# A change to a kernel

A Trainium2 kernel in raw Bass for eight cores. Each change is traced through the code before it is run; then its result is given, and at the end why.

## The reference

~~~python
import math
import jax, jax.numpy as jnp
from jax import lax
import numpy as np
D_MODEL = 2048
BATCH = 8
SEQ = 2048
DEPTH = 1
CHUNK = 64
N_META = 16
E_CONV = D_MODEL // 2
E_SSM = D_MODEL // 2
CONV_WIDTH = 31
SSM_GROUP = 16
SSM_STATE = 64
N_SSM_GROUPS = E_SSM // SSM_GROUP
NORM_EPS = 1e-6
LN_EPS = 1e-5
DT_MIN = 1e-3
DT_MAX = 1e-1
IN_SPLITS = (E_CONV, E_CONV, E_CONV, E_SSM, E_SSM, D_MODEL, D_MODEL)
IN_WIDTH = sum(IN_SPLITS)
kernel_name = "gated_conformer_s5_hybrid_block"
def _rmsnorm(x, gain):
    x32 = x.astype(jnp.float32)
    y = x32 * lax.rsqrt(jnp.mean(x32 * x32, axis=-1, keepdims=True) + NORM_EPS)
    return (y * gain.astype(jnp.float32)).astype(x.dtype)
def _layernorm(x, gain, bias):
    x32 = x.astype(jnp.float32)
    mu = jnp.mean(x32, axis=-1, keepdims=True)
    var = jnp.mean(jnp.square(x32 - mu), axis=-1, keepdims=True)
    y = (x32 - mu) * lax.rsqrt(var + LN_EPS)
    return (y * gain.astype(jnp.float32) + bias.astype(jnp.float32)).astype(x.dtype)
def _split_columns(p):
    idx = np.cumsum(IN_SPLITS)[:-1].tolist()
    return jnp.split(p, idx, axis=-1)
def _conformer_conv(v, g, z, dw_w, dw_b, ln_g, ln_b):
    a = v * jax.nn.sigmoid(g)
    a = lax.conv_general_dilated(
        a, dw_w.astype(a.dtype), window_strides=(1,),
        padding=[(CONV_WIDTH - 1, 0)],
        dimension_numbers=("NWC", "WIO", "NWC"),
        feature_group_count=E_CONV) + dw_b
    a = _layernorm(a, ln_g, ln_b)
    a = jax.nn.silu(a)
    return a * jax.nn.silu(z)
def _s5_scan(u, lam_re, lam_im, log_step, b_re, b_im, c_re, c_im, d_skip):
    bsz, L, _ = u.shape
    u32 = u.astype(jnp.float32).reshape(bsz, L, N_SSM_GROUPS, SSM_GROUP)
    lam = lax.complex(jnp.minimum(lam_re.astype(jnp.float32), -1e-4),
                      lam_im.astype(jnp.float32))
    step = jnp.exp(log_step.astype(jnp.float32))[:, None]
    lam_bar = jnp.exp(lam * step)
    b_mat = lax.complex(b_re.astype(jnp.float32), b_im.astype(jnp.float32))
    b_bar = ((lam_bar - 1.0) / lam)[..., None] * b_mat
    bu = jnp.einsum("gph,blgh->blgp", b_bar, u32.astype(jnp.complex64))
    a = jnp.broadcast_to(lam_bar, bu.shape)
    def combine(left, right):
        a_l, b_l = left
        a_r, b_r = right
        return a_r * a_l, a_r * b_l + b_r
    _, states = lax.associative_scan(combine, (a, bu), axis=1)
    c_mat = lax.complex(c_re.astype(jnp.float32), c_im.astype(jnp.float32))
    y = jnp.real(jnp.einsum("ghp,blgp->blgh", c_mat, states))
    y = y + d_skip.astype(jnp.float32).reshape(N_SSM_GROUPS, SSM_GROUP) * u32
    return y.reshape(bsz, L, E_SSM).astype(u.dtype)
def setup_inputs(seed: int = 0) -> dict:
    key = jax.random.key(seed)
    ks = jax.random.split(key, 24)
    f32 = jnp.float32
    nrm = lambda k, shape, scale: jax.random.normal(k, shape, f32) * scale
    n_idx = jnp.arange(SSM_STATE, dtype=f32)
    lam_re = -0.5 + 0.01 * jax.random.normal(ks[10], (N_SSM_GROUPS, SSM_STATE), f32)
    lam_im = math.pi * n_idx[None, :] + 0.01 * jax.random.normal(ks[11], (N_SSM_GROUPS, SSM_STATE), f32)
    log_step = jax.random.uniform(ks[12], (N_SSM_GROUPS,), f32,
                                  math.log(DT_MIN), math.log(DT_MAX))
    return {
        "x": nrm(ks[0], (BATCH, SEQ, D_MODEL), 1.0),
        "meta": nrm(ks[1], (N_META, D_MODEL), 1.0),
        "norm_g": 1.0 + nrm(ks[2], (D_MODEL,), 0.01),
        "w_in": nrm(ks[3], (D_MODEL, IN_WIDTH), D_MODEL ** -0.5),
        "b_gate": nrm(ks[4], (2 * D_MODEL,), 0.01),
        "dw_w": nrm(ks[5], (CONV_WIDTH, 1, E_CONV), CONV_WIDTH ** -0.5),
        "dw_b": nrm(ks[6], (E_CONV,), 0.01),
        "ln_g": 1.0 + nrm(ks[7], (E_CONV,), 0.01),
        "ln_b": nrm(ks[8], (E_CONV,), 0.01),
        "w_conv": nrm(ks[9], (E_CONV, D_MODEL), E_CONV ** -0.5),
        "lam_re": lam_re,
        "lam_im": lam_im,
        "log_step": log_step,
        "b_re": nrm(ks[13], (N_SSM_GROUPS, SSM_STATE, SSM_GROUP), (2 * SSM_GROUP) ** -0.5),
        "b_im": nrm(ks[14], (N_SSM_GROUPS, SSM_STATE, SSM_GROUP), (2 * SSM_GROUP) ** -0.5),
        "c_re": nrm(ks[15], (N_SSM_GROUPS, SSM_GROUP, SSM_STATE), (2 * SSM_STATE) ** -0.5),
        "c_im": nrm(ks[16], (N_SSM_GROUPS, SSM_GROUP, SSM_STATE), (2 * SSM_STATE) ** -0.5),
        "d_skip": nrm(ks[17], (E_SSM,), 1.0),
        "w_glu": nrm(ks[18], (E_SSM, E_SSM), E_SSM ** -0.5),
        "b_glu": nrm(ks[19], (E_SSM,), 0.01),
        "w_ssm": nrm(ks[20], (E_SSM, D_MODEL), E_SSM ** -0.5),
        "w_out": nrm(ks[21], (D_MODEL, D_MODEL), D_MODEL ** -0.5),
        "final_g": 1.0 + nrm(ks[22], (D_MODEL,), 0.01),
    }
def reference(x, meta, norm_g, w_in, b_gate, dw_w, dw_b, ln_g, ln_b, w_conv,
              lam_re, lam_im, log_step, b_re, b_im, c_re, c_im, d_skip,
              w_glu, b_glu, w_ssm, w_out, final_g):
    bsz = x.shape[0]
    h = jnp.concatenate(
        [jnp.broadcast_to(meta[None].astype(x.dtype), (bsz, N_META, D_MODEL)), x], axis=1)
    for _ in range(DEPTH):
        xn = _rmsnorm(h, norm_g)
        proj = jnp.einsum("bld,de->ble", xn, w_in)
        v_c, g_c, z_c, u_s, z_s, gl_c, gl_s = _split_columns(proj)
        y_c = _conformer_conv(v_c, g_c, z_c, dw_w, dw_b, ln_g, ln_b)
        y_s = _s5_scan(u_s, lam_re, lam_im, log_step, b_re, b_im, c_re, c_im, d_skip)
        y_s = jax.nn.gelu(y_s)
        y_s = y_s * jax.nn.sigmoid(jnp.einsum("ble,ef->blf", y_s, w_glu) + b_glu)
        y_s = y_s * jax.nn.silu(z_s)
        gate_c = jax.nn.sigmoid(gl_c + b_gate[:D_MODEL])
        gate_s = jax.nn.sigmoid(gl_s + b_gate[D_MODEL:])
        merged = (gate_c * jnp.einsum("ble,ed->bld", y_c, w_conv)
                  + gate_s * jnp.einsum("ble,ed->bld", y_s, w_ssm))
        h = h + jnp.einsum("bld,de->ble", merged, w_out)
    out = _rmsnorm(h, final_g)
    return out[:, N_META:, :]
~~~

## The kernel

This version passes the check below. Parts that the changes do not touch are left out, as marked.

~~~python
import heapq
import math
from contextlib import ExitStack
import numpy as np
import concourse.bass as bass
import concourse.mybir as mybir
from concourse.bass_utils import run_bass_kernel_spmd
F32 = mybir.dt.float32
BF16 = mybir.dt.bfloat16
AF = mybir.ActivationFunctionType
ALU = mybir.AluOpType
D = 2048
# ... lines 13 to 16 left out
E = 1024
# ... lines 18 to 22 left out
LN_EPS = 1e-5
# ... lines 24 to 31 left out
NPC = _o
# ... lines 33 to 35 left out
class Buf:
    __slots__ = ("ivs", "ov", "lw", "rd", "psum", "before")
    registry = {}
    def __init__(self, *ivs, psum=False):
        self.ivs, self.psum, self.lw, self.rd, self.before = ivs, psum, [], [], None
        self.ov = [self]
        seen = {id(self)}
        for (r, lo, hi) in ivs:
            lst = Buf.registry.setdefault(r, [])
            for (l2, h2, o) in lst:
                if l2 < hi and lo < h2 and id(o) not in seen:
                    seen.add(id(o))
                    self.ov.append(o)
                    o.ov.append(self)
            lst.append((lo, hi, self))
# ... lines 51 to 53 left out
class Sched:
# ... lines 55 to 57 left out
        self.src = {}
        self.slack = self.vslack = 0.0
        self.order = {e: [] for e in self.ENG}
    def op(self, eng, fns, dur, reads=(), writes=(), prio=50, dsrc=None, nbytes=0, margin=0.0, after=(),
           tab=None, parts=()):
        o = Op()
        o.eng, o.dur, o.prio, o.dsrc, o.nbytes, o.margin = eng, dur, prio, dsrc, nbytes, margin
        o.fns = fns if isinstance(fns, list) else [fns]
        o.seq, o.tab = len(self.ops), tab
        o.slack = self.slack if eng == "pe" else self.vslack if eng == "dve" else 0.0
        deps = {}
        for b in reads:
            for v in b.ov:
                for p in v.lw:
                    deps[p.seq] = p
                if v.psum:
                    for p in v.rd:
                        if p.eng != eng:
                            deps[p.seq] = p
        for b in writes:
            for v in b.ov:
                for p in v.lw:
                    deps[p.seq] = p
                for p in v.rd:
                    deps[p.seq] = p
        for b in parts:
            if b.before is None or b.rd:
                b.before = {p.seq: p for v in b.ov for p in v.lw + v.rd}
                b.lw, b.rd = [], []
            else:
                for v in b.ov:
                    if v is not b:
                        b.before.update((p.seq, p) for p in v.lw + v.rd)
            deps.update(b.before)
        for p in after:
            deps[p.seq] = p
        for b in reads:
            b.rd.append(o)
        for b in writes:
            b.lw, b.rd, b.before = [o], [], None
        for b in parts:
            b.lw.append(o)
        o.deps = [p for p in deps.values() if p is not o]
        self.ops.append(o)
        return o
# ... lines 103 to 256 left out
    def resolve(self, sems):
        self.esrc = {e: Src(sems(e)) for e in self.ENG if e != "sp"}
# ... lines 259 to 261 left out
        for _, o in self.log:
# ... lines 263 to 278 left out
            for s, (v, p) in sorted(need.items(), key=lambda kv: -kv[1][1].seq):
                if kn.get(s, 0) >= v:
                    continue
                waits.append((s.sem, v))
# ... lines 283 to 299 left out
            self.prog[e].append((waits, o, sig))
    def emit(self, name, eng):
        for waits, o, sig in self.prog[name]:
# ... lines 303 to 305 left out
            for i, fn in enumerate(o.fns):
# ... lines 307 to 309 left out
def build():
    nc = bass.Bass("TRN2", target_bir_lowering=False)
    Buf.registry = {}
    S = Sched()
    def din(name, shape):
        return nc.dram_tensor(name, list(shape), F32, kind="ExternalInput").ap()
# ... lines 316 to 326 left out
    out = nc.dram_tensor("out", [SEQ, D], F32, kind="ExternalOutput").ap()
    def scratch(name, shape):
        return nc.dram_tensor(name, list(shape), BF16).ap()
    u_scr = scratch("u_scr", [8, 8, 128, NC])
    a_scr = scratch("a_scr", [8, 8, 128, NC + 2])
    y_scr = scratch("y_scr", [8, 8, 128, NR])
    c_scr = scratch("c_scr", [8, 8, 128, NR])
    z_scr = scratch("z_scr", [16, 128, SEQ])
    k_scr = scratch("k_scr", [8, 8, 16, 240])
    m_scr = scratch("m_scr", [16, 128, 1024])
# ... lines 337 to 342 stand in the diff
            return es.enter_context(nc.sbuf_tensor(name, [128, cols], dt))
        XM = sb("XM", 16 * L, BF16)
        CY = sb("CY", 32768, BF16)
        WS = sb("WS", 16384, BF16)
        ST = sb("ST", 22320, BF16)
        SM = sb("SM", 768, F32)
        ident = sb("ident", 128, BF16)
        ones_b = sb("ones_b", 128, BF16)
        REG = {"XM": XM, "CY": CY, "WS": WS, "ST": ST, "SM": SM}
        ps2 = [es.enter_context(nc.psum_tensor(f"ps{i}", [128, 1024], F32)) for i in range(4)]
        ps = [ps2[j // 2][:, (j % 2) * 512:(j % 2 + 1) * 512] for j in range(8)]
        psB = [Buf(psum=True) for _ in range(8)]
        def sems(name):
            return es.enter_context(nc.semaphore("s_" + name))
        def view(region, lo, nbytes, dt=BF16):
            ap = REG[region][:, lo // 2:(lo + nbytes) // 2] if region != "SM" else REG[region][:, lo // 4:(lo + nbytes) // 4]
            if region != "SM" and dt is F32:
                ap = ap.bitcast(F32)
            return ap
        def tile(region, lo, nbytes, dt=BF16):
            return view(region, lo, nbytes, dt), Buf((region, lo, lo + nbytes))
        def act(out_, in_, func, bias=0.0, scale=1.0, accum=None, n=512, reads=(), writes=(), **kw):
            kw["tab"] = {AF.Sqrt: "sqrt", AF.Exp: "exp", AF.Ln: "exp", AF.Sin: "silu", AF.Tanh: "silu", AF.Silu: "silu",
                         AF.Sigmoid: "sigmoid", AF.Gelu_apprx_tanh: "gelu"}.get(func)
            if accum is None:
                f = lambda e: e.activation(out=out_, in_=in_, func=func, bias=bias, scale=scale)
            else:
                f = lambda e: e.activation(out=out_, in_=in_, func=func, bias=bias, scale=scale, accum_out=accum)
            return S.op("act", f, 0.22 + n / 1200.0, reads, writes, **kw)
        def tt(out_, in0, in1, op, n=512, rate=0.96, reads=(), writes=(), eng="dve", **kw):
            d = 0.15 + n / (rate * 1000.0) if eng == "dve" else 0.3 + n * 2.2e-3
            return S.op(eng, lambda e: e.tensor_tensor(out=out_, in0=in0, in1=in1, op=op), d, reads, writes, **kw)
# ... lines 375 to 381 left out
        def stt(out_, in0, scalar, in1, op0, op1, n=512, reads=(), writes=(), **kw):
            return S.op("dve", lambda e: e.scalar_tensor_tensor(out=out_, in0=in0, scalar=scalar, in1=in1, op0=op0,
                                                                op1=op1), 0.15 + n / 960.0, reads, writes, **kw)
# ... lines 385 to 390 left out
        def mms(lst, n, reads, writes, **kw):
            def mk(a):
                if len(a) == 5:
                    return lambda e: e.matmul(a[0], a[1], a[2], start=a[3], stop=a[4])
                return lambda e: e.matmul(a[0], a[1], a[2], start=a[3], stop=a[4], tile_position=a[5])
            return S.op("pe", [mk(a) for a in lst], len(lst) * max(n / 2400.0 + 0.003, 0.11), reads, writes, **kw)
        def transposes(lst, reads, writes, **kw):
            def mk(a):
                return lambda e: e.transpose(a[0], a[1], a[2])
            return S.op("pe", [mk(a) for a in lst], len(lst) * 0.117, reads, writes, **kw)
        def dma(q, pairs, src, nbytes, reads=(), writes=(), packets=0, store=False, **kw):
            def mk(o, i):
                return lambda e: e.dma_start(out=o, in_=i, allow_slow_non_contiguous=True)
            op = S.op(q, [mk(o, i) for o, i in pairs], (0.45 if q == "sp" else 0.55) * len(pairs), reads, writes,
                      dsrc=src, nbytes=nbytes, **kw)
            pk = packets or 128
            size = nbytes / pk
            op.weight = max(15.0, (0.0394 if q == "pool" else 0.0388) * size if size > 700 else 28.0 if size > 400 else 15.0)
            op.work = pk * op.weight / 16000.0
            op.store = store
            return op
# ... lines 412 to 417 left out
        CB = Buf()
        iota_t, iotaB = smt(258)
        mask16, maskB = smt(16)
        jp, jpB = tile("ST", 0, 512, F32)
        jf, jfB = tile("ST", 512, 512, F32)
        jg, jgB = tile("ST", 1024, 512, F32)
# ... lines 424 to 429 left out
        PAR = {}
        psm, psmB = smt(NPC)
# ... lines 432 to 457 left out
        pieces = [tile("ST", o_piece + i * PIECE, PIECE) for i in range(NPIECE)]
        piece_n = [0]
        cpiece = [tile("ST", o_piece + i * PCB, PCB) for i in range(NPC_)]
# ... lines 461 to 464 left out
        cpiece += [tile("ST", o_x + i * PCB, PCB) for i in range(16)]
# ... lines 466 to 477 left out
        Lre, LreB = tile("ST", o_pw, 64 * POWN * 4, F32)
        Lim, LimB = tile("ST", o_pw + 64 * POWN * 4, 64 * POWN * 4, F32)
        wsl = [tile("WS", i * 4096, 4096) for i in range(8)]
        def wload(slot, src_ap, prio, n=2048, k=16, **kw):
# ... lines 482 to 499 left out
        def proj(wv, wB, lc, rhs, n, xb, bank, prio=P_MAIN, nk=16, halves=2):
# ... lines 501 to 511 left out
            return tile("ST", lo, 4 * n, F32)
# ... lines 513 to 531 left out
        ts(mk1, mk0, MAGIC, MAGIC, ALU.add, ALU.subtract, n=16, reads=(mk0B,), writes=(mk1B,), prio=P5)
        tt(mask16, mk0, mk1, ALU.is_equal, n=16, reads=(mk0B, mk1B), writes=(maskB,), prio=P5)
        s5p, s5pB = tile("ST", o_t + 512, 768, F32)
# ... lines 535 to 559 left out
            MG, MGB = tile("ST", o_y + 2560, 4352, F32)
            kt, ktB = tile("ST", o_c, 4 * POWN, F32)
# ... lines 562 to 593 left out
        CHB = 16 * NC * 4
# ... lines 595 to 599 left out
        rst = [tile("ST", o_y + i * 4 * NC, 4 * NC, F32) for i in range(2)]
        assert o_sq + CHB // 2 + 24 * NC <= 65536
        ones_f, onesfB = tile("ST", o_t, 512, F32)
# ... lines 603 to 616 left out
        sqB = [[Buf(("CY", o_sq + q * (CHB // 4) + i * (CHB // 8), o_sq + q * (CHB // 4) + (i + 1) * (CHB // 8)))
                for i in range(2)] for q in range(2)]
        def x_chunk(j):
# ... lines 620 to 642 left out
            r_, rB = rst[j % 2]
# ... lines 644 to 650 left out
        act(wrm, hpi, AF.Ln, n=1, reads=(hpiB,), writes=(wrmB,), prio=0)
# ... lines 652 to 670 left out
        ths = [tile("ST", o_th + i * 4 * NC, 4 * NC, F32) for i in range(3)]
# ... lines 672 to 674 left out
        def wnext(i, prio, ahead=None):
# ... lines 676 to 679 left out
        def vg_tile(m, j, wg, wgB, wv, wvB, halves=2):
# ... lines 681 to 689 left out
            pi, pt, pB = chunk_piece()
# ... lines 691 to 694 left out
        def unit(tile_, m, slabs):
            ws, done = [], []
            def mk(j):
                def f():
                    if j == 0:
                        ws.extend(v for i, prio, ahead in slabs for v in wnext(i, prio, ahead)[:2])
                    done.append(tile_(m, j, *ws))
                    if j == 7:
                        units.append(done)
                return f
# ... lines 705 to 707 left out
        def u_tile(m, j, wv, wB, halves=2):
# ... lines 709 to 711 left out
            pi, pt, pB = chunk_piece()
# ... lines 713 to 721 left out
        for _, j, i in order:
# ... lines 723 to 747 left out
        KSs = [tile("ST", o_k + i * 960, 960) for i in range(2)]
        Y2 = [tile("ST", o_y + i * 4096, 4096) for i in range(2)]
# ... lines 750 to 757 left out
        def s5_mats(m):
# ... lines 759 to 766 left out
            bc, bcB = bcp[m % 2]
# ... lines 768 to 780 left out
            for q in range(2):
                g0 = 8 * m + 4 * q
                for dst, dB, k0, nk, a1, a1B, a2, a2B, op in (
                        (C4, CB_, 0, 9, c1, bcB, c2, bcB, ALU.subtract), (W4, WtB, 9, 8, q1, q1B, q4, q4B, ALU.add)):
# ... lines 785 to 794 left out
                    tt(dst[:, 4 * q:4 * q + 4, :, :], p1, p2, op, n=n, reads=(prd[0][1], prd[1][1]), parts=(dB,),
# ... lines 796 to 798 left out
            transposes([(pT[:, g * 128:(g + 1) * 128], Wt[:, g * 128:(g + 1) * 128], ident[:, :]) for g in range(8)],
                       (WtB, CB), (psB[bk],), prio=P5B)
            p3 = pT.rearrange("p (g s) -> p g s", g=8)
            V3 = V.rearrange("p (g s) -> p g s", g=8)
            Vs3 = Vs.rearrange("p (g s) -> p g s", g=8)
            cp("act", V3, p3, n=1024, reads=(psB[bk],), writes=(VB,), prio=P5B)
            cp("act", Vs3[:, :, 0:64], p3[:, :, 64:128], n=512, reads=(psB[bk],), parts=(VsB,), prio=P5B)
            act(Vs3[:, :, 64:128], p3[:, :, 0:64], AF.Copy, scale=-1.0, n=512, reads=(psB[bk],), parts=(VsB,), prio=P5B)
            C3 = C.rearrange("p (g c) -> p g c", g=8)
            C16 = C3[:, :, 16:144]
            Cs3 = Cs.rearrange("p (g c) -> p g c", g=8)
            cp("act", Cs3[0:64], C16[64:128], n=1024, reads=(CB_,), parts=(CsB,), prio=P5B)
            act(Cs3[64:128], C16[0:64], AF.Copy, scale=-1.0, n=1024, reads=(CB_,), parts=(CsB,), prio=P5B)
            bk = side_bank()
            W3 = Wt.rearrange("p (g c) -> p g c", g=8)
            mms([(ps[bk][32 * q:32 * q + 32, xx * 128:(xx + 1) * 128], W3[:, xx * 4 + q, 96:128],
                  C3[:, xx * 4 + q, 0:128], True, True, (0, 32 * q)) for xx in range(2) for q in range(4)], 128,
                (WtB, CB_), (psB[bk],), prio=P5B)
            pk = ps[bk][:, 0:256].rearrange("p (x c) -> p x c", x=2)
            for xx in range(2):
                stt(KS3[:, xx, 112:128], mask16, PAR["dsk"][:, 2 * m + xx:2 * m + xx + 1], pk[:, xx, 0:16], ALU.mult,
                    ALU.add, n=16, reads=(maskB, psmB, psB[bk]), parts=(KSB,), prio=P5B)
            cp("dve", KS3[:, :, 128:240], pk[:, :, 16:128], n=224, reads=(psB[bk],), parts=(KSB,), prio=P5B)
            kB = Buf()
            kd = k_scr[m].rearrange("(x q) h c -> q h x c", x=2)
            dma("sp", [(kd[q], KS3[32 * q + 16:32 * q + 32, :, :]) for q in range(4)], f"ks{m % 2}", 64 * 960, (KSB,), (kB,),
                prio=P5B, packets=128, store=True)
            Lo3 = Lo.rearrange("p (g c) -> p g c", g=8)
            kr = k_scr[m].rearrange("g h c -> h g c")
            dma("sp", [(Lo3[16 * j:16 * j + 16, :, :], kr[:, :, 112 - 16 * j:240 - 16 * j]) for j in range(8)],
                f"lo{m % 2}", 128 * 2048, (kB,), (LoB,), prio=P5B, packets=1024)
        def s5_block(m):
            Q = MATS[m % 2]
            (V, VB), (Vs, VsB), (C, CB_), (Cs, CsB), (Lo, LoB) = Q["V"], Q["Vs"], Q["C"], Q["Cs"], Q["Lo"]
            V3, Vs3, Cs3, Lo3 = [a.rearrange("p (g c) -> p g c", g=8) for a in (V, Vs, Cs, Lo)]
            C3 = C.rearrange("p (g c) -> p g c", g=8)
            u2, u2B = U2[m % 2]
            u3 = u2.rearrange("p (g c) -> p g c", g=8)
            dma("sp", [(u2, u_scr[m].rearrange("j (h g) c -> (j h) (g c)", g=8))], f"u2{m % 2}", 128 * 4128, uscB[m],
                (u2B,), prio=10)
            y2, y2B = Y2[m % 2]
            y3 = y2.rearrange("p (g c) -> p g c", g=8)
            for gp in range(4):
# ... lines 842 to 844 left out
                for gg in range(2):
                    og = om8[:, 8 * m + 2 * gp + gg:8 * m + 2 * gp + gg + 1]
                    act(P3[:, gg, :], iota_t[:, 0:257], AF.Copy, scale=og, n=257, reads=(iotaB, om8B), parts=(tabPB,),
                        prio=8)
                    act(R3[:, gg, :], iota_t[:, 0:257], AF.Identity, scale=og, bias=magic, n=257,
                        reads=(iotaB, om8B, magicB), parts=(tabRB,), prio=8)
                stt(tabP, tabR, MAGIC, tabP, ALU.subtract, ALU.subtract, n=514, reads=(tabPB, tabRB), writes=(tabPB,),
                    prio=8)
                act(t4[:, :, 1, :], P3, AF.Sin, scale=-TWO_PI, n=514, reads=(tabPB,), parts=(tbB,), prio=8)
                act(tabR, tabP, AF.Abs, n=514, reads=(tabPB,), writes=(tabRB,), prio=8)
                act(t4[:, :, 0, :], R3, AF.Sin, bias=hpi, scale=-TWO_PI, n=514, reads=(tabRB, hpiB), parts=(tbB,),
                    prio=8)
                for gg in range(2):
                    g = 2 * gp + gg
# ... lines 859 to 865 stand in the diff
                    x_, xB = gx[g % 2]
                    d_, dB = gd[g % 2]
                    d3 = d_.rearrange("p (b c) -> p b c", b=2)
                    tt(t3, pv[:, :, 0:257], t4[:, gg, :, :], ALU.mult, n=514, reads=pB + (tbB,), writes=(tB,), prio=10)
                    tt(v_, t3[:, 0, :], t3[:, 1, :], ALU.add, n=257, reads=(tB,), writes=(vB,), prio=10)
                    S.op("dve", lambda e, x_=x_, v_=v_, G=G: e.tensor_tensor_scan(
                        out=x_, data0=mag8[:, G:G + 1].broadcast_to([128, 257]), data1=v_, initial=0.0,
                        op0=ALU.mult, op1=ALU.add), 0.69, (vB, mag8B), (xB,), prio=10)
                    tt(d3, x_[:, 1:257].unsqueeze(1).broadcast_to([128, 2, 256]), t4[:, gg, :, 1:257], ALU.mult, n=512,
# ... lines 875 to 881 stand in the diff
                (yscB[m],), prio=10, store=True)
        A2 = [tile("ST", o_x + i * 4160, 4160) for i in range(2)]
        C2 = [tile("ST", o_c, 4096), tile("ST", 9240, 4096)]
        TZ = [tile("WS", lo + i * 2560, 2560) for lo in (24576, 16384) for i in range(3)]
        CB_t = [tile("CY", m * 4096, 4096) for m in range(8)]
        YS_t = [tile("CY", 32768 + m * 4096, 4096) for m in range(8)]
        cscB = [Buf() for _ in range(8)]
        tz_n = [0]
        def conv(m):
# ... lines 891 to 894 left out
            def group(gp):
                S.slack = 10.0
                if gp == 0:
                    dma("sp", [(a2, a_scr[m].rearrange("j (h g) c -> (j h) (g c)", g=8))], f"a2{m % 2}", 128 * 4160, ascB[m],
# ... lines 899 to 901 left out
                dma("pool", [(tz, w_dw[4 * m + gp])], f"tz{i}", 128 * 1280 * 4, (ascB[m][4],), (tzB,), prio=29)
# ... lines 903 to 905 left out
                for gg in range(2):
                    g = 2 * gp + gg
                    mms([(ps[bk][:, gg * 256:gg * 256 + 256], z4[:, gg, d, :], a3[:, g, 4 - d:260 - d], d == 0, d == 4)
                         for d in range(5)], 256, (tzB, a2B), (psB[bk],), prio=P_MAIN)
                for gg in range(2):
                    g = 2 * gp + gg
                    act(c3[:, g, :], ps[bk][:, gg * 256:gg * 256 + 256], AF.Identity, scale=0.5,
                        bias=PAR["dwb"][:, 8 * m + g:8 * m + g + 1], n=256, reads=(psB[bk], psmB), parts=(c2B_,),
                        prio=2)
                if gp == 3:
                    dma("sp", [(c_scr[m].rearrange("j (h g) r -> (j h) (g r)", g=8), c2_)], "c2", 128 * 4096, (c2B_,), (cscB[m],),
                        prio=14, store=True)
            return [lambda gp=gp: group(gp) for gp in range(4)]
        def braid(tiles, groups):
            n, at = len(groups), 0
            for i, f in enumerate(tiles):
                f()
                while at < n and (i + 1) * (n + 1) >= (at + 1) * len(tiles):
                    groups[at]()
                    at += 1
        PLAN = (((2, 3), (), 0), ((4,), (3,), 4), ((5,), (4,), 5), ((6,), (5,), 5), ((7,), (6,), 6), ((), (7,), 4), ((), (), 0), ((), (), 0))
        groups = [f for i in range(8) for f in conv(i)]
        S.slack = 10.0
        s5_mats(0)
        for m in range(8):
# ... lines 931 to 933 left out
            braid([f for i in us for f in u(i)] + [f for i in gs for f in vg(i)], [groups.pop(0) for i in range(cs)])
            s5_block(m)
        zscB = [[Buf() for _ in range(4)] for _ in range(16)]
# ... lines 937 to 940 left out
        CBv = CY[:, 0:16384].rearrange("p (m t) -> p m t", m=8)
        YSv = CY[:, 16384:32768].rearrange("p (m t) -> p m t", m=8)
        CBq = [[Buf(("CY", m * 4096 + n * 1024, m * 4096 + n * 1024 + 1024)) for n in range(4)] for m in range(8)]
        YSq = [[Buf(("CY", 32768 + m * 4096 + n * 1024, 32768 + m * 4096 + n * 1024 + 1024)) for n in range(4)]
               for m in range(8)]
        YSh = [[Buf(("CY", 32768 + m * 4096 + h * 2048, 32768 + m * 4096 + h * 2048 + 2048)) for h in range(2)] for m in range(8)]
        more = [tile("ST", 13336 + i * 1024, 1024) for i in range(6)]
        zp_n = [0]
        def z_piece():
            i = zp_n[0] % 12
            zp_n[0] += 1
            return (i, *(pieces + more)[i])
        def z_out(mm, n, src, sB, place=piece):
# ... lines 954 to 960 stand in the diff
            mm = i // 2 + 8 * (i % 2)
            if n == 0:
                zw[mm] = wload(i % 4, w_main[24 + mm], 31)
            wv, wB, _ = zw[mm]
            bk = main_bank()
# ... lines 966 to 973 stand in the diff
            v = XMv[:, 4 * q:4 * q + 4, 2 * n * NC:(2 * n + 2) * NC].rearrange("p k (j c) -> p k j c", j=2)[:, :, :, 2:NC]
            return v, [XB[2 * n][q], XB[2 * n + 1][q]]
        def token_first(h, prio):
            for i in range(2):
                (b11, r11), (b12, r12) = xq(2 * h, i), xq(2 * h + 1, i)
                tt(b12, b12, b11, ALU.subtract, n=2048, rate=1.92, reads=r11 + r12, writes=r12, prio=prio)
        def token_sums(h, ts_, tb_, prio=4.5):
# ... lines 981 to 984 left out
            for i in range(2):
                (t1, r1), (b22, r22) = xq(n1, i), xq(n1, 2 + i)
                tt(f(t2, i), b22, t1, ALU.subtract, reads=r22 + r1, writes=(tb_[0][i],), **kw)
            for i in range(2):
                b11, r11 = xq(n0, i)
                tt(f(t3, i), f(t2, i), b11, ALU.subtract, reads=r11 + [tb_[0][i]], writes=(tb_[1][i],), **kw)
            for i in range(2):
                b21, r21 = xq(n0, 2 + i)
                tt(f(t4, i), b21, f(t2, i), ALU.subtract, reads=r21 + [tb_[0][i]], writes=(tb_[2][i],), **kw)
        def product(bk, wv, wB, rhs, rB, first):
            def mk(k):
                return lambda e: e.matmul(ps[bk], wv[:, k, :], rhs(k), start=first and k == 0, stop=k == 7, skip_group_check=True)
            return S.op("pe", [mk(k) for k in range(8)], 8 * 0.2157, [wB] + rB, (psB[bk],), prio=P_MAIN)
        def row_sums(wc, ws_, wb, s_, sB_, prio, vs=6.0):
# ... lines 999 to 1002 left out
            tt(s2, s1, wc[:, 0:8, :], ALU.subtract, reads=(s1B, wc0B), writes=(s2B,), **kw)
            tt(ws_[:, 0:8, :], wc[:, 0:8, :], ws_[:, 0:8, :], ALU.subtract, reads=(wc0B, ws0B), writes=(ws0B,), **kw)
# ... lines 1005 to 1008 left out
        Tz = [YSv[:, :, 1024:1536], YSv[:, :, 1536:2048], view("WS", 24576, 8192).rearrange("p (k t) -> p k t", k=8)]
        TzB = [[Buf(*[("CY", 32768 + k * 4096 + 2048 + 1024 * e, 32768 + k * 4096 + 3072 + 1024 * e) for k in range(4 * i, 4 * i + 4)])
                for i in range(2)] for e in range(2)]
        TzB.append([Buf(("WS", 24576 + 4096 * i, 28672 + 4096 * i)) for i in range(2)])
        zset = []
        for i in range(2):
            lo = 16384 * i
            w = [tile("WS", lo + 4096 * e, 4096) for e in range(2)]
            hb = [Buf(("WS", lo + 2048 * u_, lo + 2048 * u_ + 2048)) for u_ in range(4)]
            sums = [tile("WS", 8192 + 4096 * i + 2048 * e, 2048) for e in range(2)]
            zset.append(([t.rearrange("p (k n) -> p k n", k=16) for t, _ in w], [b for _, b in w], hb,
                         [t.rearrange("p (k n) -> p k n", k=8) for t, _ in sums], [b for _, b in sums]))
        zst = [tile("ST", lo, 2048, F32) for lo in (22528, 24576, 26624)]
        zs4 = [(lambda tb: (tb[0].rearrange("p (k n) -> p k n", k=8), tb[1]))(tile("ST", lo, 2048)) for lo in (28672, 40960)]
        zst_n = [0]
        gscB = [Buf() for _ in range(4)]
# ... lines 1025 to 1032 left out
        S.slack = 0.0
        backs = []
        def back(t, scr, name, b):
            backs.append(dma("sp", [(t[0].rearrange("p (j r) -> p j r", j=8), scr.rearrange("j p r -> p j r"))], name, 128 * 4096,
                             (b,), (t[1],), prio=13, packets=1024, after=backs[-2:-1]))
        for m in range(8):
            back(CB_t[m], c_scr[m], f"cb{m}", cscB[m])
        def ys_half(h, aft):
            for m in range(8):
                backs.append(dma("sp", [(YSv[:, m, 1024 * h:1024 * h + 1024].rearrange("p (j r) -> p j r", j=4),
                                         y_scr[m][4 * h:4 * h + 4].rearrange("j p r -> p j r"))], f"ys{m}", 128 * 2048, (yscB[m],),
                                 (YSh[m][h],), prio=2 if h else 13, packets=512, after=() if h else backs[-3:-2]))
            for m in range(0, 8, 4):
                hs = [YSv[:, i, 1024 * h:1024 * h + 1024] for i in range(m, m + 4)]
                bs = [YSh[i][h] for i in range(m, m + 4)]
                S.op("act", [lambda e, a=a: e.activation(out=a, in_=a, func=AF.Gelu_apprx_tanh) for a in hs], 4.3, bs, bs, prio=2.8 if h else 3.5,
                     tab="gelu", after=aft)
# ... lines 1050 to 1052 left out
        def z_pair(h, m):
# ... lines 1054 to 1059 left out
            ba, bb, bc = z_bank(), z_bank(), z_bank()
            g0, g1, g2 = zslot(), zslot(), zslot()
            def head():
                for e in range(2 * fresh):
                    dma("pool", [((wc, ws_)[e], w_main[(32, 24)[e] + m].rearrange("p (k n) -> p k n", k=16))], f"z{m % 2}{e}",
# ... lines 1065 to 1069 left out
            def body():
                product(bb, a12, wc1B, xk(n0, 1), rq(n0, 1), True)
                if fresh:
                    tt(s4, a12, s2, ALU.subtract, n=1024, rate=1.92, reads=(s2B, wc1B), writes=(s4B,), prio=8)
# ... lines 1074 to 1077 left out
                product(bc, s1, s1B, xk(n1, 0), rq(n1, 0), True)
                product(ba, ws_[:, 0:8, :], ws0B, tk(Tz[1]), TzB[1], False)
                cp("act", g2[0], ps[ba], reads=(psB[ba],), writes=(g2[1],), prio=2.5)
                tt(g2[0], ps[bc], g2[0], ALU.add, reads=(psB[bc], g2[1]), writes=(g2[1],), prio=3)
                z_out(m, n1, *g2)
            def tail():
                product(ba, ws_[:, 8:16, :], ws1B, tk(Tz[2]), TzB[2], False)
                z_out(m, n0, ps[ba], psB[ba])
                product(bc, s4, s4B, xk(n1, 1), rq(n1, 1), False)
                gm = tt(g1[0], ps[bc], g1[0], ALU.add, reads=(psB[bc], g1[1]), writes=(g1[1],), prio=3)
                z_out(8 + m, n1, *g1)
                if h == 0 and 3 <= m < 7:
                    i = m - 3
                    dma("pool", [(g_scr[2 * i:2 * i + 2], w_glu[2 * i:2 * i + 2])], f"gc{i}", 128 * 2048 * 4, (), (gscB[i],), prio=34,
                        after=(gm,))
            return head, body, tail
        pairs = [z_pair(0, m) for m in range(PLAIN, 8)] + [z_pair(1, m) for m in range(7, PLAIN - 1, -1)]
        token_sums(0, Tz, TzB)
        pairs[0][0]()
        for i, (_, body, tail) in enumerate(pairs):
            body()
            if i + 1 < len(pairs):
                pairs[i + 1][0]()
            tail()
            if i + 1 == 8 - PLAIN:
# ... lines 1103 to 1132 stand in the diff
            i = zr_n[0] % 2 if mm > 7 else 2 + (mm + 3 * h) % 5
            zr_n[0] += 1
            dma("sp", [(zr[i][0], z_scr[mm][:, h * 1024:(h + 1) * 1024])], f"zr{i}", 128 * 2048,
                (zscB[mm][2 * h], zscB[mm][2 * h + 1]), (zr[i][1],), prio=prio)
            return zr[i]
        ln_n = 0
        for h, ms in ((0, range(PLAIN)), (1, range(PLAIN)), (0, range(PLAIN, 8)), (1, range(7, PLAIN - 1, -1))):
            for m in ms:
                z_, zB = z_load(8 + m, h, PL)
                for n in (2 * h, 2 * h + 1):
                    c_ = CBv[:, m, n * 512:(n + 1) * 512]
                    l_, lB = lnt[ln_n % 3]
                    ln_n += 1
                    tt(l_, c_, mean[n][0], ALU.subtract, reads=(CBq[m][n], mean[n][1]), writes=(lB,), prio=PL)
                    tt(l_, l_, rstd[n][0], ALU.mult, reads=(lB, rstd[n][1]), writes=(lB,), prio=PL)
                    act(l_, l_, AF.Silu, bias=PAR["lnb"][:, m:m + 1], scale=PAR["lng"][:, m:m + 1], reads=(lB, psmB),
                        writes=(lB,), prio=PL)
                    tt(c_, l_, z_[:, (n % 2) * 512:(n % 2) * 512 + 512], ALU.mult, reads=(lB, zB), writes=(CBq[m][n],),
                       prio=PL)
        gg = [tile("ST", 22528 + i * 1024, 1024) for i in range(8)]
        ys_half(1, (lne,))
# ... lines 1154 to 1161 left out
        for i in range(8):
            t, b = tile("WS", i * 2048, 2048)
            dma("sp", [(t, g_scr[i])], f"wg{i}", 128 * 2048, (gscB[i // 2],), (b,), prio=6)
            wg.append((t.rearrange("p (k n) -> p k n", k=8), b))
        for n in range(4):
            h = n // 2
            for m in range(8):
# ... lines 1169 to 1172 left out
                glu_o = act(gg[m][0], ps[bk], AF.Tanh, scale=0.5, bias=bgh[:, m:m + 1], reads=(psB[bk], bghB), writes=(gg[m][1],),
                    prio=3)
            for m in range(8):
                stt(YSv[:, m, n * 512:(n + 1) * 512], gg[m][0], 1.0, YSv[:, m, n * 512:(n + 1) * 512], ALU.add, ALU.mult,
# ... lines 1177 to 1185 left out
        MGB_ = [[Buf(("XM", j * L * 2 + q * 1024, j * L * 2 + q * 1024 + 1024)) for q in range(2)] for j in range(16)]
        mscB = [[Buf() for _ in range(2)] for _ in range(16)]
        mst = [tile("ST", 38912 + i * 1024, 1024) for i in range(4)]
        gst = [tile("ST", lo, 2048, F32) for lo in (22528, 24576, 26624, 28672, 16384, 18432, 20480)]
# ... lines 1190 to 1193 left out
        T3, T2, T4 = [view("ST", lo, 8192).rearrange("p (k t) -> p k t", k=8) for lo in (30720, 0, 8192)]
        TB = [[Buf(("ST", lo + i * 4096, lo + i * 4096 + 4096)) for i in range(2)] for lo in (30720, 0, 8192)]
        marks = []
        gset = []
        for i in range(2):
# ... lines 1199 to 1201 left out
            hb = [[Buf(("WS", lo + 4096 * e + 2048 * u_, lo + 4096 * e + 2048 * u_ + 2048)) for u_ in range(2)] for e in range(2)]
            sums = [tile("WS", lo + 12288 + 2048 * e, 2048) for e in range(2)]
            gset.append((v, [b for _, b in w], hb, [t.rearrange("p (k n) -> p k n", k=8) for t, _ in sums], [b for _, b in sums]))
        bset = []
        for i in range(2):
            lo = 16384 * i + 8192
            quart = [Buf(("WS", lo + 1024 * u_, lo + 1024 * u_ + 1024)) for u_ in range(4)]
            bsum = [(lambda tb: (tb[0].rearrange("p (k n) -> p k n", k=4), tb[1]))(tile("WS", lo + 4096 + 1024 * u_, 1024)) for u_ in range(4)]
            bset.append((quart, bsum))
        def merge(h, j, q, g0, g1):
            (a, aB), (b, bB) = g0, g1
            if h and j < 2 * BP:
                mt, mB = mst[marks_n[0] % 2]
                marks.append(tt(mt, a, b, ALU.add, reads=(aB, bB), writes=(mB,), prio=3))
                dma("sp", [(n_scr[j][:, q * 512:q * 512 + 512], mt)], f"ms{marks_n[0] % 2}", 128 * 1024, (mB,), (nscB[j][q],), prio=5,
                    store=True)
# ... lines 1218 to 1222 left out
            mt, mB = mst[(2 * j + q) % 4]
            mk = tt(mt, a, b, ALU.add, reads=(aB, bB), writes=(mB,), prio=3)
            dma("sp", [(m_scr[j][:, q * 512:q * 512 + 512], mt)], f"ms{(2 * j + q) % 4}", 128 * 1024, (mB,), (mscB[j][q],), prio=5,
                store=True)
# ... lines 1227 to 1243 left out
        def single(h, j):
# ... lines 1245 to 1253 left out
            ba, bb, bc = any_bank(), any_bank(), any_bank()
# ... lines 1255 to 1279 left out
        held_g = [gst[i] for i in (1, 2, 4, 3, 5, 6)] + [tile("ST", 40960, 2048, F32), gst[0]]
# ... lines 1281 to 1286 left out
        def branch_sums(r):
            v, q_ = srcs[r]
            cut = lambda n, kh: v[:, 4 * kh:4 * kh + 4, n * 512:n * 512 + 512]
            rd = lambda n, kh: [q_[k][n] for k in range(4 * kh, 4 * kh + 4)]
# ... lines 1291 to 1296 left out
        def gate_unit(j):
# ... lines 1298 to 1313 left out
            def body():
                load(2, w_br[j])
                ba, bb, bc = bk
# ... lines 1317 to 1327 left out
            def tail():
                ba, bb, bc = bk
# ... lines 1330 to 1335 left out
        def branch_unit(j):
# ... lines 1337 to 1340 left out
            def prod(bank, w, wB, rhs, rB, first):
                def mk(k):
                    return lambda e: e.matmul(ps[bank], w[:, k, :], rhs[:, k, :], start=first and k == 0, stop=k == 3, skip_group_check=True)
# ... lines 1344 to 1348 left out
            def data(r, n, kh):
                v, q_ = srcs[r]
# ... lines 1351 to 1407 left out
        for i, (_, body, tail) in enumerate(gunits):
# ... lines 1409 to 1430 left out
        for n in range(2):
            src = w_out[0].rearrange("p (k t) -> p k t", k=16)[:, :, n * 512:n * 512 + 512]
            for q in range(4):
                dma("pool", [(WOv[0][:, 4 * q:4 * q + 4, n * 512:n * 512 + 512], src[:, 4 * q:4 * q + 4, :])],
                    f"wo{n}{q}", 128 * 4 * 512 * 4, (), (WOB[n][q],), prio=34, packets=512,
                    after=() if q == 3 else (marks[2 + 4 * (3 * n + q)],))
        def w_load(n, qs, prio):
            src = o_scr.rearrange("p (k t) -> p k t", k=16)[:, :, (n % 2) * 512:(n % 2) * 512 + 512]
# ... lines 1439 to 1451 left out
        jk = [tile("ST", 36864 + i * 1024, 1024) for i in range(2)]
# ... lines 1453 to 1461 left out
        So = [[(lambda tb: (tb[0].rearrange("p (k n) -> p k n", k=8), tb[1]))(tile("ST", 24576 + 6144 * i + 2048 * e, 2048))
               for e in range(3)] for i in range(2)]
# ... lines 1464 to 1486 left out
        def o_load(p, hf, g, prio=7):
# ... lines 1488 to 1522 left out
        def o_quad(p, g):
# ... lines 1524 to 1527 left out
            ba, bb, bc = any_bank(), any_bank(), any_bank()
            def prod(bk, a, aB, rhs, rB, first):
                def mk(k):
                    return lambda e: e.matmul(ps[bk], a[:, k, :], rhs(k), start=first and k == 0, stop=k == 7, skip_group_check=True)
# ... lines 1532 to 1566 left out
        def o_last(p, hf):
# ... lines 1568 to 1570 left out
            parts = [(0, 0, 512), (1, 0, 512), (2, 0, 512), (3, 0, 256), (3, 256, 512)]
# ... lines 1572 to 1649 left out
        for _, o in S.log:
            if o.dsrc is not None:
                last[id(o.ev[0])] = o.ev
        with nc.allow_non_contiguous_dma(reason="small parameter layouts"):
            with nc.Block() as block:
                @block.sync
                def _(e):
                    S.emit("sp", e)
                    for src, v in last.values():
                        e.wait_ge(src.sem, v)
# ... lines 1660 to 1673 left out
def lay_out(p):
# ... lines 1675 to 1717 left out
    bc = np.stack([np.concatenate(a, 0) for a in ((br, bi), (bi, br), (cr, ci), (ci, cr))])
# ... lines 1719 to 1747 left out
~~~

## The check

Each version is built for the chip and then run in the instruction-level simulator with its race detector on. The run must end, and the outputs must be finite and agree with the reference within bounds. A version can fail by a data race, a semaphore race, a deadlock, NaN or inf, wrong values, a read of memory that it has not written, or a refusal by the build. The simulator fills memory that was never written with NaN and refuses most reads of bytes that still belong to an earlier tile. The race detector takes semaphore waits and drains, with what follows from them, as order. Queue order serves between TensorE's matmuls and transposes, except in the row-tile case below; on another engine it does not order a compute instruction's write after an earlier compute instruction's read, whatever the distance. It also counts as data races, when nothing orders them, two engines on one PSUM bank and 32-partition quadrant, reads included; two matmuls from different row tiles of one tiling mode into one bank and quadrant; and two Pool instructions in which different Q7 cores both read or both write the same 16 partitions, the cores being counted from each operand's start partition. A wait on an engine's compute instruction covers its earlier compute instructions. Most reads of SBUF or PSUM bytes last written under another tensor's name are refused, padding included.

## Change 1, to the kernel above

~~~diff
--- before.py
+++ after.py
@@ -337,6 +337,7 @@
     n_scr = scratch("n_scr", [16, 128, 1024])
     o_scr = scratch("o_scr", [128, 16384])
     g_scr = scratch("g_scr", [8, 128, 1024])
+    l_scr = nc.dram_tensor("l_scr", [2, 2048], F32).ap()
     es = ExitStack()
     with es:
         def sb(name, cols, dt):
@@ -859,7 +860,7 @@
                     G = 8 * m + g
                     pv, pB, _ = pair()
                     mms([(pv[:, 0, 0:257], V3[:, g, :], u3[:, g, 0:257], True, True),
-                         (pv[:, 1, 0:257], Vs3[:, g, :], u3[:, g, 0:257], True, True)], 257, (VB, VsB, u2B), pB, prio=10, margin=2.5)
+                         (pv[:, 1, 0:257], Vs3[:, g, :], u3[:, g, 0:257], True, True)], 257, (VB, VsB, u2B), pB, prio=10, margin=1.5)
                     t_, tB = gt[g % 2]
                     t3 = t_.rearrange("p (b c) -> p b c", b=2)
                     v_, vB = gv[g % 2]
@@ -875,7 +876,7 @@
                        reads=(xB, tbB), writes=(dB,), prio=10)
                     yo = ps[7][:, gg * 256:gg * 256 + 256]
                     mms([(yo, Lo3[:, g, :], u3[:, g, 2:258], True, False), (yo, C3[:, g, 16:144], d3[:, 0, :], False, False),
-                         (yo, Cs3[:, g, :], d3[:, 1, :], False, True)], 256, (LoB, CB_, CsB, u2B, dB), (psB[7],), prio=9, margin=2.5)
+                         (yo, Cs3[:, g, :], d3[:, 1, :], False, True)], 256, (LoB, CB_, CsB, u2B, dB), (psB[7],), prio=9, margin=1.5)
                 cp("act", y3[:, 2 * gp:2 * gp + 2, :], ps[7].rearrange("p (g c) -> p g c", g=2), n=512,
                    reads=(psB[7],), parts=(y2B,), prio=9)
             dma("sp", [(y_scr[m].rearrange("j (h g) r -> (j h) (g r)", g=8), y2)], f"y2{m % 2}", 128 * 4096, (y2B,),
@@ -954,7 +955,7 @@
             pi, pt, pB = place()
             act(pt, src, AF.Silu, n=512, reads=(sB,), writes=(pB,), prio=3)
             dma("sp", [(z_scr[mm][:, n * 512:(n + 1) * 512], pt)], f"pc{pi}", 128 * 1024, (pB,), (zscB[mm][n],), prio=5, store=True)
-        PLAIN = 2
+        PLAIN = 1
         zw = {}
         def z_tile(i, n):
             S.slack = 0.0
@@ -966,8 +967,8 @@
             proj(wv, wB, 0, rt(n), 512, xrt(n), bk)
             z_out(mm, n, ps[bk], psB[bk], z_piece)
         zt = [lambda i=i, n=n: z_tile(i, n) for i in range(2 * PLAIN) for n in range(4)]
-        braid(zt[0:14], groups)
-        for f in zt[14:]:
+        braid(zt[0:7], groups)
+        for f in zt[7:]:
             f()
         S.slack = 0.0
         def xq(n, q):
@@ -1103,30 +1104,32 @@
                 token_sums(1, Tz, TzB)
         mean = [tile("ST", 6144 + n * 2048, 2048, F32) for n in range(4)]
         rstd = [tile("ST", 14336 + n * 2048, 2048, F32) for n in range(4)]
-        sq, sqB = tile("ST", 30720, 8192)
-        sq3 = sq.rearrange("p (m t) -> p m t", m=8)
+        sqm = [tile("ST", 30720 + 4096 * i, 4096) for i in range(2)]
+        stat = [tile("ST", 6144 + 2048 * i, 2048, F32) for i in range(2)]
         lnt = [tile("ST", 30720 + i * 2048, 2048, F32) for i in range(3)]
         PL = 15
-        lnv = []
-        for n in range(4):
-            h = n // 2
-            for m in range(0, 8, 2):
-                act(sq3[:, m:m + 2, :], CBv[:, m:m + 2, n * 512:(n + 1) * 512], AF.Square, n=1024, reads=[CBq[m][n], CBq[m + 1][n]],
-                    parts=(sqB,), prio=PL)
-            b1_, b2_ = 4, 5
-            mms([(ps[b1_], ones_b[:, :], CBv[:, m, n * 512:(n + 1) * 512], m == 0, m == 7) for m in range(8)], 512,
-                [CB] + [CBq[m][n] for m in range(8)], (psB[b1_],), prio=PL)
-            mms([(ps[b2_], ones_b[:, :], sq3[:, m, :], m == 0, m == 7) for m in range(8)], 512, (CB, sqB), (psB[b2_],),
-                prio=PL)
-            (mt, mB), (rt_, rB) = mean[n], rstd[n]
-            S.op("act", lambda e, mt=mt, b1_=b1_: e.mul(out=mt, in_=ps[b1_], mul=1.0 / E), 0.65, (psB[b1_],), (mB,), prio=PL)
-            tt(rt_, mt, mt, ALU.mult, reads=(mB,), writes=(rB,), prio=PL)
-            var = stt(rt_, ps[b2_], 1.0 / E, rt_, ALU.mult, ALU.subtract, reads=(psB[b2_], rB), writes=(rB,), prio=PL)
-            lnv.append(var)
-        for n in range(4):
-            act(rstd[n][0], rstd[n][0], AF.Ln, bias=LN_EPS, reads=(rstd[n][1],), writes=(rstd[n][1],), prio=2.3, after=lnv)
-        for n in range(4):
-            lne = act(rstd[n][0], rstd[n][0], AF.Exp, scale=-0.5, reads=(rstd[n][1],), writes=(rstd[n][1],), prio=2.3)
+        def lane_sums(bank, src, rd, m):
+            def mk(n):
+                return lambda e: e.matmul(ps[bank][32 * n:32 * n + 32, :], ones_b[:, 0:32], src[:, n * 512:(n + 1) * 512], start=m == 0,
+                                          stop=m == 7, tile_position=(0, 32 * n), skip_group_check=True)
+            S.op("pe", [mk(n) for n in range(4)], 0.3, [CB] + rd, (psB[bank],), prio=PL)
+        for m in range(8):
+            q_, qB = sqm[m % 2]
+            act(q_, CBv[:, m, :], AF.Square, n=2048, reads=CBq[m], writes=(qB,), prio=PL)
+            lane_sums(4, CBv[:, m, :], CBq[m], m)
+            lane_sums(5, q_, [qB], m)
+        (mt, mB), (rt_, rB) = stat
+        S.op("act", lambda e: e.mul(out=mt, in_=ps[4], mul=1.0 / E), 0.65, (psB[4],), (mB,), prio=3)
+        tt(rt_, mt, mt, ALU.mult, reads=(mB,), writes=(rB,), prio=3)
+        var = stt(rt_, ps[5], 1.0 / E, rt_, ALU.mult, ALU.subtract, reads=(psB[5], rB), writes=(rB,), prio=3)
+        act(rt_, rt_, AF.Ln, bias=LN_EPS, reads=(rB,), writes=(rB,), prio=2.3)
+        lne = act(rt_, rt_, AF.Exp, scale=-0.5, reads=(rB,), writes=(rB,), prio=2.3)
+        for i, (t, b, name, all_) in enumerate(((mt, mB, "bc0", mean), (rt_, rB, "bc1", rstd))):
+            lB = Buf()
+            dma("sp", [(l_scr[i:i + 1, n * 512:n * 512 + 512], t[32 * n:32 * n + 1, :]) for n in range(4)], ("s5p", "psm")[i], 2048, (b,),
+                (lB,), prio=2, packets=1, store=True)
+            dma("sp", [(view("ST", (6144, 14336)[i], 8192, F32), l_scr[i].partition_broadcast(128))], name, 128 * 8192, (lB,),
+                [v for _, v in all_], prio=2)
         zr = [tile("ST", lo, 2048) for lo in (36864, 38912, 16384, 18432, 20480, 38912, 40960)]
         zr_n = [0]
         def z_load(mm, h, prio):
~~~

### Trace

1. The diff, hunk by hunk.
 - `l_scr`: a new F32 DRAM scratch of [2, 2048].
 - `s5_block`: two `margin` values go from 2.5 to 1.5 on PE ops.
 - `PLAIN` goes from 2 to 1, which affects `zt`, `pairs` and the `ms` ranges.
 - `braid(zt[0:14], groups)` becomes `braid(zt[0:7], groups)`.
 - The statistics are rewritten. `sqm` is ST 30720..38912, two slots. `stat` is ST 6144..8192 and 8192..10240. Banks 4 and 5 are filled by 32-column tiles. One Ln and one Exp replace four of each. Four SP DMAs go through `l_scr`, with sources "s5p", "psm", "bc0", "bc1".

2. Margins. `margin` is stored on the op and does not enter `deps`. It can move an op in the schedule, but data edges come from `reads`, `writes` and `parts`, and both calls keep theirs: `(VB, VsB, u2B), pB` and `(LoB, CB_, CsB, u2B, dB), (psB[7],)`. The schedule lines that consume `margin` are left out. No data edge is lost here.

3. `braid` with fewer tiles. PLAN takes 0+4+5+5+6+4 = 24 of the 32 conv groups, so 8 remain. With n = 8 and 7 tiles, the test is (i+1)*9 >= (at+1)*7. At i=0, 9 >= 7 emits one group, and 9 >= 14 stops. At i=3, 36 >= 35 lets `at` reach 5. At i=6, 63 >= 56 lets `at` reach 8. All 8 groups are emitted, so every `c_scr` block is written before the `back` loads. Closed.

4. Coverage of z under PLAIN=1. `zt` has i in 0..1 and gives mm = 0 and 8, four n each: 8 tiles, 7 braided and one after. `pairs` covers m = 1..7 for h=0 and m = 7..1 for h=1. The test `i + 1 == 8 - PLAIN` fires after seven pairs, at the boundary between halves. `ms` visits 0, then 1..7. `3 <= m < 7` still gives `gscB` 0..3. Each `zscB[mm][n]` has a writer. Parts of `z_pair` are left out and are not judged.

5. The lane matmuls: are they legal and correctly accumulated? For m=0, n=0..3 the output is `ps[bank][32 * n:32 * n + 32, :]`, 512 fp32, one full bank, with `tile_position=(0, 32 * n)` matching the output's start partition. The moving operand is 512 bf16 columns over 128 partitions, and the stationary one is `ones_b[:, 0:32]`. `start=m == 0` is used once per quadrant. The Trainium skill's page "PSUM — Partial Sum Buffer" says that a first matmul clears bits over the bank and only the quadrants it writes, so the start of n=1 does not disturb n=0. At m=7 `stop` is set. All four use row position 0, so no two row tiles meet in a bank. Partition 32n+i of bank 4 ends with the sum over 1024 channels for tokens n*512... This is sound.

6. `sqm` recycling. m=0 writes slot 0, `lane_sums(5, q_, [qB], 0)` reads it, and m=2 writes slot 0 again. The write takes every reader in `v.rd`, so it depends on that PE op. The square reads `CBv[:, m, :]` with `CBq[m]`, four Bufs covering m*4096..m*4096+4096. `lnt` overlaps ST 30720..36864 through the registry, so it also waits. Closed.

7. The elementwise part. `mt` = bank 4 / 1024 on ScalarE. `rt_` = mt², then `ps[5]/1024 - rt_`, with one PSUM input. Then Ln with `LN_EPS` and Exp with -0.5. All operands are [128, 512] F32. After Exp, `rt_` at ST 8192..10240 holds the correct rstd: partition 32n has token chunk n.

8. The bounce, i=0. The store takes `t[32 * n:32 * n + 1, :]` for n=0..3, each [1, 512], into `l_scr[0:1, n*512...]`. The load waits through `lB` and writes `view("ST", (6144, 14336)[i], 8192, F32)`, i.e. ST 6144..14336 on 128 partitions, with `[v for _, v in all_]` as writes, the four `mean` Bufs. Where does that leave `rt_`?

9. `mean[1]` is `tile("ST", 6144 + 1 * 2048, 2048, F32)`, i.e. 8192..10240. `stat[1]` is also 6144 + 2048 = 8192..10240. The i=0 load therefore overwrites exactly the bytes of `rt_` with floats 512..1023 of `l_scr[0]`, on every partition.

10. Could the i=1 store of `rt_` run before that load? The tuple order puts `mt` and "bc0" first, so the i=0 load is created first. Its write deps include the Exp that wrote `rB`. The i=1 store is created afterwards and reads `(b,)` = `rB`. In `op`, `for v in b.ov: for p in v.lw` visits `mean[1]`'s Buf, since `Buf.registry` joins overlapping ST intervals, and its `lw` is now the i=0 load. The store must wait for the load. Priority cannot reverse a dependency, so the destructive order is fixed on every schedule and is fully waited, which also rules out a race.

11. Values by hand. The i=1 store sends partitions 0, 32, 64, 96 of ST 8192..10240. All four now hold mean[512..1023]. `l_scr[1]` becomes that row four times, and "bc1" spreads it over ST 14336..22528, the `rstd` tiles. The true rstd is lost. `rstd[n]` is then the mean of tokens in chunk 1, a small number of either sign.

12. Effect. `tt(l_, l_, rstd[n][0], ALU.mult)` yields nearly (c - mean) * mean instead of unit variance. Silu of this with `lng` and `lnb` is finite but far too small, so the convolution branch nearly disappears. By scale, y_c has an rms near 0.36 (0.6 times 0.6), halved by the gate, then carried through unit-gain `w_conv` and `w_out`: about 0.18 against h of unit size. That is a large error on all tokens, well past bf16 rounding. No Ln or division follows the bad value, so nothing becomes NaN.

13. Remaining places. "s5p" and "psm" appear to reuse earlier sources; their lines are left out. The DRAM round trip is ordered by `lB`: the write is registered, then read. `l_scr[i].partition_broadcast(128)` repeats a source row. The Trainium skill's page "DMA: Bandwidth & Descriptors" says that a source may repeat. The later `mean` reads get correct data from bc0.

14. Ranking. The overwrite of `rt_` by the bc0 load is certain and fully ordered, over initialized memory under the same tensor `ST`, so neither a race nor a stale read should be reported. The left-out lines around reused DMA sources are only a possibility. The forecast is that the run ends with finite outputs that disagree with the reference.

Verdict before the run: it gives wrong values (chance of passing: 4 in 100).

### Result

The version gave wrong values.

~~~text
output 0 (8, 2048, 2048): relative error 1.894e-01 (under 2e-2 is asked for); farthest at (0, 946, 2018): 1.6976922750473022 for 0.42916035652160645
~~~

## Trying a fix

Steps 8 to 11 found it: the "bc0" load destroys `stat[1]` at ST 8192, hence relative error 1.894e-01 against 2e-2, with 1.6976922750473022 for 0.42916035652160645 at (0, 946, 2018). With the loads and stores created in this order, `rt_` needs bytes outside `mean`; 14336, its own broadcast's destination, suffices.

~~~diff
--- before.py
+++ after.py
@@ -1106,5 +1106,5 @@
         rstd = [tile("ST", 14336 + n * 2048, 2048, F32) for n in range(4)]
         sqm = [tile("ST", 30720 + 4096 * i, 4096) for i in range(2)]
-        stat = [tile("ST", 6144 + 2048 * i, 2048, F32) for i in range(2)]
+        stat = [tile("ST", 6144 + 8192 * i, 2048, F32) for i in range(2)]
         lnt = [tile("ST", 30720 + i * 2048, 2048, F32) for i in range(3)]
         PL = 15
~~~

`rt_` now occupies 14336..16384, outside the "bc0" destination 6144..14336. The "bc1" load overwrites it only after its own store has read it, ordered by `lB` and by the overlapping Bufs. No space is added, since `rstd[0]` already lies there. The new order lets the second store run without waiting for "bc0"; the sources "s5p" and "psm" are distinct, so a semaphore race is a small remaining risk, likely tied to left-out lines. Chance of passing: 92 in 100.

The patched version passed the check.

The run confirms that the moved `stat[1]` gives values within bounds, and that reusing "s5p" and "psm" raised no race; the patched version was not run on a chip. The patch cures the fault: of the two broadcast loads only "bc1" now writes the bytes of `rt_`, and it waits for the store of `rt_`. It gives up no hunk of the change. The margins and `PLAIN = 1` passed together with the rest, but none was tested alone.

## Why change 1 failed

The rule is in the code: `op` derives its edges from creation order, so a load created before the store whose source it overwrites runs first, fully waited. Before the change, `(mt, mB), (rt_, rB) = mean[n], rstd[n]` computed each statistic in its own tile and no broadcast load wrote there. A chip would be harmed too, since the waits themselves enforce the wrong order (not run).

The trace in hindsight. Steps 9 and 10 decided it: the equal byte range, and the edge that puts the load before the second store. One sentence of step 12 is false: the bad value does pass through a division, since the reference's final `_rmsnorm(h, final_g)` scales `h` by a reciprocal root of its own mean square. The values stay finite because `h` keeps about unit size, so the forecast holds. The estimate of about 0.18 in step 12 was a guess at scale, and it came close to the result. The left-out lines named in steps 2, 4 and 13 did not carry the verdict. The patched version keeps the lane matmuls, `sqm`, the reused sources, the reduced margins and `PLAIN = 1`, so the check accepts them together.

To carry over. When small results are bounced through DRAM and broadcast back over a wider range, compare the bytes of each broadcast target with every source not yet stored. A tracker that builds edges in creation order will faithfully enforce an overwrite that is created before the read.
